# A change to a kernel

A Trainium2 kernel in raw Bass. Each change is traced through the code before it is run; then its result is given, and at the end why.

## The inputs

From the reference program:

~~~python
D_MODEL = 1024
BATCH = 1
SEQ = 256
DEPTH = 1
GLA_HEADS = 4
GLA_DK = 64
GLA_DV = 128
GLA_LOWRANK = 16
GLA_TAU = 16.0
GLA_CHUNK = 64
MOBA_HEADS = 8
MOBA_DH = 64
MOBA_BLOCK = 256
MOBA_TOPK = 3
MOBA_QCHUNK = 128
REL_BUCKETS = 32
REL_MAX_DIST = 128
MEM_LEN = 256
MEM_HEADS = 4
MEM_DH = 128
N_GROUPS = 4
EXPERTS_PER_GROUP = 8
N_EXPERTS = N_GROUPS * EXPERTS_PER_GROUP
TOPK_IN_GROUP = 2
D_EXPERT = 512
MOE_BLOCK = 128
EPS = 1e-6
GLA_QK = GLA_HEADS * GLA_DK
GLA_V = GLA_HEADS * GLA_DV
MOBA_W = MOBA_HEADS * MOBA_DH
MEM_W = MEM_HEADS * MEM_DH
IN_SPLITS = (GLA_QK, GLA_QK, GLA_V, GLA_V, GLA_LOWRANK, MOBA_W, MOBA_W, MOBA_W, D_MODEL, D_MODEL)
D_IN = sum(IN_SPLITS)
SPLIT_POINTS = tuple(sum(IN_SPLITS[:i + 1]) for i in range(len(IN_SPLITS) - 1))
DEPTH_2 = 2
DIFF_HEADS = 4
DIFF_HEAD_DIM = 64
DIFF_WIDTH = DIFF_HEADS * 2 * DIFF_HEAD_DIM
SB_HEADS = 8
SB_HEAD_DIM = 64
SB_WIDTH = SB_HEADS * SB_HEAD_DIM
IN_COLS = 3 * DIFF_WIDTH + 3 * SB_WIDTH + 2 * D_MODEL
def setup_inputs(seed=0):
    out = dict(first_inputs(seed))
    for name, value in second_inputs(seed + 1).items():
        if name != "x":
            out[name + "_2"] = value
    return out
def setup_inputs(seed=0):
    import zlib
    import numpy as np
    out = dict(_drawn_inputs(seed))
    spreads = {}
    factors = {'g_mem': 4.167,
     'g_cross': 3.888,
     'b_gate_2': 8.0,
     'diff_subln_2': 4.814,
     'norm_ffn_2': 3.074,
     'norm_final_2': 8.043,
     'g_moe': 3.242,
     'b_router_group': 8.0,
     'b_router_expert': 3.523}
    for name, (base, spread) in spreads.items():
        noise = np.random.default_rng([zlib.crc32(name.encode()), seed]).standard_normal(out[name].shape)
        drawn = base * np.exp(spread * noise) if base else spread * noise
        out[name] = __import__('jax').numpy.asarray(drawn.astype(out[name].dtype))
    for name, factor in factors.items():
        out[name] = (out[name] * factor).astype(out[name].dtype)
    return out
~~~

## The kernel

This version passes the check below. Parts that the changes do not touch are left out, as marked.

~~~python
import math
from contextlib import ExitStack
import concourse.bass as bass
import numpy as np
from concourse import mybir
F32 = mybir.dt.float32
F32R = mybir.dt.float32r
BF16 = mybir.dt.bfloat16
I32 = mybir.dt.int32
U32 = mybir.dt.uint32
ALU = mybir.AluOpType
ACT = mybir.ActivationFunctionType
AX = mybir.AxisListType.X
P = 128
T = 256
TB = T // P
D = 1024
KT = D // P
EPS = 1e-6
BIG = 1.0e30
HALF = 512
NE = 32
PAIRS = NE // 2
# ... lines 24 to 28 left out
RING = 6
# ... lines 30 to 37 left out
ROWS = {}
# ... lines 39 to 42 left out
    ROWS[_name] = (_n, _k)
    _n += _k
NROWS = _n
# ... lines 46 to 49 left out
        at, n = table[name]
# ... lines 51 to 83 left out
def group_plan():
# ... lines 85 to 97 left out
    g += ["n_cross", "cq0", "cq1"] + [f"cs{h}" for h in range(4)]
    g += ["ct0", "ct1", "co0", "ct2", "co1", "ct3", "co2", "co3"]
# ... lines 100 to 108 stand in the diff
            if h in (0, 2, 4):
                s += [f"bz{h + 2}", f"bz{h + 3}"]
# ... lines 111 to 117 left out
        s += [f"pa{i}" for i in range(4)] + [f"pb{i}" for i in range(4)] + [f"ou{i}" for i in range(4)]
        s += ["n_ffn"]
# ... lines 120 to 126 stand in the diff
    for name in first:
        plan[name] = (bank, use[bank])
# ... lines 129 to 149 left out
RAW = 2
assert len(FIRST_CHUNKS) % RAW == 0 and len(LAYER_CHUNKS) % RAW == 0
GROUPS = 3 * PAIRS
CHUNK = {}
LAST_GROUP = {}
for _i, (_name, _g) in enumerate(FIRST_CHUNKS):
    CHUNK[_name] = (_i % RAW, _i // RAW)
    LAST_GROUP[_name] = _g
for _l in range(LAYERS):
    for _i, (_name, _g) in enumerate(LAYER_CHUNKS):
        CHUNK[f"{_name}.{_l}"] = (_i % RAW, len(FIRST_CHUNKS) // RAW + _l * len(LAYER_CHUNKS) // RAW + _i // RAW)
# ... lines 161 to 167 stand in the diff
        def sb(name, shape, dt=F32):
            return ctx.enter_context(nc.sbuf_tensor(name, shape, dt))
        def sem(name):
            return ctx.enter_context(nc.semaphore(name))
        tail = sb("tail", [P, 2048])
        xres = sb("xres", [P, KT, T])
        hn = sb("hn", [P, KT, T])
        ca = sb("ca", [P, CA_W])
        cb = sb("cb", [P, CB_W])
        gcol = sb("gcol", [P, 128])
        SQ = sb("SQ", [P, 2048])
        TMP = sb("TMP", [P, 1536])
        sm = sb("sm", [P, 96])
        cnt = sb("cnt", [P, 1], I32)
        with ExitStack() as over:
            hx, G, SZ, KV, ring = (over.enter_context(nc.sbuf_tensor(n, [P, w], F32)) for n, w in (
# ... lines 184 to 193 left out
        parts = sb("parts", [P, 4, 4096], F32R)
        ps = [ctx.enter_context(nc.psum_tensor(f"bank{i}", [P, HALF], F32)) for i in range(8)]
        hankel_dram = nc.dram_tensor("hankel_rows", (8, 384), F32, kind="Internal").ap()
        def view(t, at, *dims):
            n = int(np.prod(dims))
            v = t[:, at:at + n]
            if len(dims) == 2:
                return v.rearrange("p (a b) -> p a b", b=dims[1])
            if len(dims) == 3:
                return v.rearrange("p (a b c) -> p a b c", b=dims[1], c=dims[2])
            return v
        def const(tile, table, name):
            at, n = table[name]
# ... lines 207 to 213 stand in the diff
        wide = [ring[:, s, :].rearrange("p (k n) -> p k n", k=8) for s in range(RING)]
        tall = [ring[:, s, :].rearrange("p (k n) -> p k n", k=4) for s in range(RING)]
        tail_w = view(tail, 0, 2, 1024)
        stores = ((ring[:, 2], ring[:, 3]), (ring[:, 4], ring[:, 5]), (ring[:, 0], ring[:, 1]), (hx[:, :], SZ[:, :]))
        def piece(store, j):
            return stores[store][j // 2][:, 2048 * (j % 2):2048 * (j % 2) + 2048]
# ... lines 220 to 223 left out
        hn_parts = (hnr[:, 0], hnr[:, 1])
        z_parts = (view(SKr, 2048, KT, T), view(SKr, 0, KT, T))
# ... lines 226 to 232 stand in the diff
        hankel = view(SZ, 2048, 8, T)
        rev, buckets, urow = G[:, 0:128], G[0:32, 128:512], G[0:8, 512:896]
        relb = G[0:32, 896:904]
        grows = G[0:NROWS, 1024:1152]
        bias = view(tail, 0, 8, T)
# ... lines 238 to 255 left out
        qc, oc = view(G, 0, 4, T), view(G, 1024, 4, T)
        cprob = [view(G, at, TB, T) for at in (2048, 2560, 4096, 4608)]
# ... lines 258 to 264 stand in the diff
        lg = view(KV, 1348, TB, 36)
        gu, y = SQ[:, 0:HALF], SQ[:, HALF:D]
        rt = SQ[:, 1024:1324]
        zero = SQ[:, 1324:1644].bitcast(BF16)
# ... lines 269 to 275 left out
        dq, dk, dv = view(G, 0, 4, T), view(G, 1024, 4, T), view(G, 2048, TB, HALF)
# ... lines 277 to 283 left out
        y_out = view(G, 0, TB, D)
        bank_full = [sem(f"bank_full{i}") for i in range(8)]
        bank_free = [sem(f"bank_free{i}") for i in range(8)]
        slot_landed = [sem(f"slot_landed{i}") for i in range(RAW)]
        store_landed = [sem(f"store_landed{i}") for i in range(4)]
        over_landed = [sem(f"over_landed{i}") for i in range(3)]
        tail_landed, const_in, rows_in, mem_in, x_in, bias_in, small_in, router_in, cb_in, lam_in = (
            sem(n) for n in ("tail_landed", "const_in", "rows_in", "mem_in", "x_in", "bias_in", "small_in",
                             "router_in", "cb_in", "lam_in"))
        urow_masked, urow_stored, hankel_in = sem("urow_masked"), sem("urow_stored"), sem("hankel_in")
        high_made, low_made, down_used = sem("high_parts_made"), sem("low_parts_made"), sem("down_chunk_used")
# ... lines 295 to 300 stand in the diff
        gla_softplus, gla_diffs, gla_exps, gla_scaled = (sem(n) for n in ("gla_softplus", "gla_diffs", "gla_exps", "gla_scaled"))
        hsq_ready, og_ready, merged_ready = sem("hsq_ready"), sem("og_ready"), sem("merged_ready")
        logit_ready, exp_ready, prob_ready = sem("logit_ready"), sem("exp_ready"), sem("prob_ready")
        z_sig, rotated = sem("z_sigmoid"), sem("rotated")
        route_diff, route_exp, mask_ready, keys_ready, count_ready = (sem(n) for n in (
            "route_diff", "route_exp", "mask_ready", "keys_ready", "count_ready"))
        blank, passed, iota_moved = sem("blank"), sem("passed"), sem("iota_moved")
        sb_logs, sb_rem, sb_exp, sb_prob = (sem(n) for n in ("sb_logs", "sb_rem", "sb_exp", "sb_prob"))
# ... lines 309 to 314 left out
        def b(name):
            return ps[PLAN[name][0]]
        def full(eng, name):
            eng.wait_ge(bank_full[PLAN[name][0]], PLAN[name][1] + 1)
# ... lines 319 to 323 left out
        def emptied(eng, name):
            eng.wait_ge(bank_free[PLAN[name][0]], PLAN[name][1] + 1)
        def freed(ins, name):
            ins.then_inc(bank_free[PLAN[name][0]], 1)
        def used(eng, name):
            if name.startswith("down"):
                eng.wait_ge(down_used, 5 * int(name[-1]) + int(name[4]) + 1)
            else:
# ... lines 332 to 338 stand in the diff
            w_in, w_in2 = a["w_in"][0], a["w_in_2"]
            sp.dma_start(ca[:, :], a["consts"][:, 0:CA_W]).then_inc(const_in, 16)
            sp.dma_start(grows, a["gains"]).then_inc(rows_in, 16)
            sp.dma_start(mem_tok, a["mem"][0].rearrange("(t p) n -> p t n", p=P)).then_inc(mem_in, 16)
            sp.dma_start(x_tok, a["x"][0].rearrange("(t p) n -> p t n", p=P)).then_inc(x_in, 16)
            sp.dma_start(relb, a["rel_bias"][:, :]).then_inc(bias_in, 16)
            sp.dma_start(rev, a["consts"][:, CA_W + CB_W:CA_W + CB_W + 128]).then_inc(bias_in, 16)
            sp.dma_start(buckets, a["consts"][0:32, CA_W + CB_W + 128:CA_W + CB_W + 512]).then_inc(bias_in, 16)
            def cols(w, at, n=HALF):
# ... lines 348 to 356 stand in the diff
                before = ALL_CHUNKS[i - RAW] if i >= RAW else None
                if before in SPLIT:
                    sp.wait_ge(low_made, 2 * SPLIT.index(before) + 2)
# ... lines 360 to 362 left out
            for i, (name, _) in enumerate(FIRST_CHUNKS):
                slot = i % RAW
# ... lines 365 to 371 left out
                elif name in ("ckv_k", "ckv_v"):
                    fetch(slot, wide[slot], cols(a["w_ckv"][0], HALF * (name == "ckv_v")), 8)
                elif name == "cq":
# ... lines 375 to 381 stand in the diff
                        w, k = (a["w_exp_gate"], a["w_exp_up"])[j // 2][0], 4
                        src = w[2 * pair + j % 2].rearrange("(p k) n -> p k n", p=P)[:, 4 * part_of:4 * part_of + 4]
# ... lines 384 to 390 stand in the diff
            used(sp, "out1")
            fill(0, 1, 1, store_landed[1])
            fill(1, 0, 3, store_landed[3])
# ... lines 394 to 402 stand in the diff
                o = moe_sems[1]
                sp.wait_ge(m["used"], GROUPS)
                for j in range(3):
                    fill(0, j, j, over_landed[j])
                with sp.Fori(1, OVER_PASSES * PAIRS) as i:
                    for j in range(3):
                        sp.wait_ge(o["used"], i * 3 + (j - 2))
                        fill(i % PAIRS, j, j, over_landed[j])
                sp.wait_ge(o["used"], OVER_PASSES * GROUPS)
            sp.wait_ge(m["used"], GROUPS - 1)
            for l in range(LAYERS):
                off2 = dict(dq=0, dk=512, dv=1024, sq=1536, sk=2048, sv=2560, ga0=3072, ga1=3584, gb0=4096, gb1=4608)
                for i, (name, _) in enumerate(LAYER_CHUNKS):
                    slot = i % RAW
# ... lines 417 to 423 stand in the diff
                        fetch(slot, tall[slot], rows4(a["w_o_sb_2"][l]), 4)
                    elif name in ("out0", "out1"):
# ... lines 426 to 454 left out
        def _(pe):
# ... lines 456 to 473 left out
            def split_tile(chunk, src, name, mt, fresh=None):
                half = mt % 2
                if half == 0:
                    room(pe, name)
                for k in range(KT):
                    ready(chunk, k)
                    if fresh and k % 2 == 0:
                        pe.wait_ge(fresh[0], fresh[1] + k // 2 + 1)
                    for i, (ws, xs) in enumerate(PASSES):
                        m = mm(b(name)[:, T * half:T * half + T], part(chunk, ws)[:, k, P * mt:P * mt + P], src[xs][:, k, :],
                               start=k == 0 and i == 0, stop=k == KT - 1 and i == 2)
                if half:
                    fin(m, name)
            def split_f(chunk, src, names, fresh=None):
                for j, name in enumerate(names):
                    split_tile(chunk, src, name, 2 * j, fresh if j == 0 else None)
                    split_tile(chunk, src, name, 2 * j + 1)
# ... lines 491 to 512 left out
            def norm_sum(name):
                n = NORMS.index(name)
                room(pe, name)
                sqv = view(SQ, 0, KT, T)
                for k in range(KT):
                    if k % 2 == 0:
                        pe.wait_ge(sq_ready, 4 * n + k // 2 + 1)
                    m = mm(b(name)[:, 0:T], ones, sqv[:, k, :], start=k == 0, stop=k == KT - 1)
                fin(m, name)
            def to_features(src, names, skip_room=False):
                for j, name in enumerate(names):
                    room(pe, name)
                    for kk in range(2):
                        for tb in range(TB):
                            m = tr(b(name)[:, kk * T + tb * P:kk * T + tb * P + P],
                                   src[:, tb, (2 * j + kk) * P:(2 * j + kk + 1) * P], ident)
                    fin(m, name)
# ... lines 530 to 754 left out
            fin(m, "rank")
# ... lines 756 to 763 stand in the diff
                    for tb in range(TB):
                        m = mm(ps[2][:, 2 * SLOTS * k:2 * SLOTS * (k + 1)], htok[:, tb, P * k:P * k + P], sel[:, tb, :],
# ... lines 766 to 780 stand in the diff
                            w = piece(store_of(h), c)
# ... lines 782 to 803 stand in the diff
                        at = D * (kk % 2) + HALF * half
                        m = mm(ps[3][SLOTS * c:SLOTS * (c + 1), :], hidT[:, kk, SLOTS * e:SLOTS * (e + 1)],
                               w[:, at:at + HALF], start=kk == 0, stop=kk == 3)
                m.then_inc(s["used"], 1)
            s = moe_sems[0]
# ... lines 809 to 820 stand in the diff
                    pe.wait_ge(blank, q + 2)
                    gather(o, q * (PAIRS + 1))
                    with pe.Fori(0, PAIRS) as p:
                        n = q * PAIRS + p
                        pair(o, n, q * (PAIRS + 1) + p, lambda j: j, lambda j: pe.wait_ge(over_landed[j], n * 64 + 64))
                    pe.wait_ge(o["y_out"], q * PAIRS + (PAIRS + 1))
# ... lines 827 to 843 stand in the diff
                for i, (t, name) in enumerate(((dq, "rq"), (dk, "rk"))):
# ... lines 845 to 848 left out
                pe.wait_ge(hn_split, 4 * SPLIT_NORMS.index("n_attn" + x) + 4)
# ... lines 850 to 953 left out
        def _(act):
            A = nc.scalar.activation
            chain = [0]
            def link(ins):
                chain[0] += 1
                ins.then_inc(act_chain, 1)
                act.wait_ge(act_chain, chain[0])
# ... lines 961 to 967 left out
            def take(name, dst, scale=1.0, func=ACT.Copy):
                full(act, name)
                n = dst.shape[-1] if len(dst.shape) == 3 else None
                src = b(name)[:, :] if n is None else b(name)[:, :].rearrange("p (a b) -> p a b", b=n)
                freed(A(dst, src, func, scale=scale), name)
            def take_permuted(name, dst, k, part_of):
                n = HALF // k
                full(act, name)
                freed(A(dst.rearrange("t (k p) -> t p k", k=k)[:, n * part_of:n * part_of + n, :],
                        b(name)[:, :].rearrange("t (p k) -> t p k", k=k), ACT.Copy), name)
            def two(t, j):
# ... lines 979 to 986 stand in the diff
                    if beside:
# ... lines 988 to 996 stand in the diff
                    freed(A(hroot[:, 2 * i:2 * i + 2, :], b(name)[:, :].rearrange("p (a b) -> p a b", b=T), ACT.Sqrt,
                            bias=eps_col, scale=1.0 / P), name)
            for j in range(4):
                take(f"mt{j}", two(mem_f, j))
# ... lines 1001 to 1009 stand in the diff
                      ACT.Copy).then_inc(high_made, 1)
            def hn_highs(name, tiles=range(4)):
                for j in tiles:
                    act.wait_ge(h_ready, 8 * NORMS.index(name) + 2 * j + 2)
                    A(two(hn_parts[0], j), two(hn, j), ACT.Copy).then_inc(hn_high, 1)
            def z_highs(n):
                for j in range(4):
                    act.wait_ge(merged_ready, 4 * n + j + 1)
# ... lines 1018 to 1023 stand in the diff
            norm_root("n_mix")
            hn_highs("n_mix")
# ... lines 1026 to 1093 left out
            def cross_exp(h):
# ... lines 1095 to 1097 left out
                for tb in range(TB):
                    last = A(cprob[h][:, tb, :], b(f"cs{h}")[:, T * tb:T * tb + T], ACT.Exp, bias=nm(i, tb),
                             scale=P ** -0.5, accum_out=sums(i, tb))
# ... lines 1101 to 1109 left out
            A(e4, d4, ACT.Exp).then_inc(route_exp, 1)
            act.wait_ge(route_diff, 2)
            A(ex2, dm, ACT.Exp).then_inc(route_exp, 1)
            for j in range(4):
                take_permuted(f"ht{j}", htok[:, j // 2, :], 8, j % 2)
# ... lines 1115 to 1125 stand in the diff
                A(y, ps[3][:, :], ACT.Copy).then_inc(s["y_out"], 1)
# ... lines 1127 to 1163 stand in the diff
                    causal_exp(i0 + h, [p1[h % 2], p2[h % 2]])
                def sb_exps(h):
                    for i in (h, h + 1):
                        full(act, f"bz{i}{x}")
                        last = A(stick[i % 4], b(f"bz{i}{x}")[:, 0:384], ACT.Abs, scale=64 ** -0.5)
                    link(last)
                    for i in (h, h + 1):
                        last = A(stick[i % 4], stick[i % 4], ACT.Exp, scale=-1.0)
# ... lines 1172 to 1247 left out
        def _(dve):
            v = nc.vector
            chain = [0]
            def link(ins):
                chain[0] += 1
                ins.then_inc(dve_chain, 1)
                dve.wait_ge(dve_chain, chain[0])
            def two(t, j):
                return t[:, 2 * j:2 * j + 2, :]
            def src_of(name, dst):
                return b(name)[:, :] if len(dst.shape) == 2 else b(name)[:, :].rearrange("p (a b) -> p a b", b=dst.shape[-1])
            def take(name, dst):
                full(dve, name)
                freed(v.tensor_copy(dst, src_of(name, dst)), name)
# ... lines 1262 to 1264 left out
            def residual(names, at=0):
                for j, name in enumerate(names, at):
                    full(dve, name)
                    freed(v.tensor_tensor(two(xres, j), src_of(name, two(xres, j)), two(xres, j), ALU.add), name)
            def norm_apply(name, src, dst, row, at=0):
                emptied(dve, name)
                link(v.reciprocal(root, root))
                for k in range(KT):
                    v.scalar_tensor_tensor(dst[:, k, :], src[:, k, :], gain(row, at + k), root, ALU.mult, ALU.mult).then_inc(h_ready, 1)
                    if name in SPLIT_NORMS and k >= 3 and k % 2:
                        hn_low(name, k // 2 - 1)
                if name in SPLIT_NORMS:
                    hn_low(name, 3)
            def hn_low(name, j):
                dve.wait_ge(hn_high, 4 * SPLIT_NORMS.index(name) + j + 1)
                v.tensor_tensor(two(hn_parts[1], j), two(hn, j), two(hn_parts[0], j).bitcast(F32), ALU.subtract).then_inc(hn_split, 1)
            def gain_apply(row, at, j, ready=h_ready):
                for k in (2 * j, 2 * j + 1):
                    v.tensor_scalar(hn[:, k, :], xres[:, k, :], gain(row, at + k), None, ALU.mult).then_inc(ready, 1)
            def over_tiles(t):
                return t.rearrange("p (a c) -> p a c", a=1).to_broadcast([P, 2, T])
            def low(chunk, halves=(0, 1)):
                r = SPLIT.index(chunk)
                for i in halves:
                    dve.wait_ge(high_made, 2 * r + i + 1)
# ... lines 1290 to 1295 stand in the diff
            freed(v.tensor_copy(gcol[:, 0:NROWS], b("gains")[:, 0:NROWS]), "gains")
# ... lines 1297 to 1302 stand in the diff
            freed(v.tensor_copy(urow[:, 0:T], b("bucket")[0:8, 0:T]), "bucket")
            for j in range(4):
# ... lines 1305 to 1314 left out
            for t in range(2):
                last = v.tensor_scalar(za[:, t, :], b("alpha")[:, T * t:T * t + T], gain("b_alpha", t), None, ALU.add)
# ... lines 1317 to 1432 left out
            def xg_low(l, j):
                dve.wait_ge(xg_high, 4 * l + j + 1)
                v.tensor_tensor(two(z_parts[1], j), two(hn, j), two(z_parts[0], j).bitcast(F32), ALU.subtract).then_inc(xg_split, 1)
# ... lines 1436 to 1552 left out
            v.memset(y, 0.0).then_inc(moe_sems[0]["y_out"], 1)
# ... lines 1554 to 1563 left out
            v.tensor_scalar(key, key, -1.0, None, ALU.add).then_inc(count_ready, 1)
            dve.wait_ge(count_ready, 1)
            def select(s, e):
                for tb in range(TB):
# ... lines 1568 to 1587 stand in the diff
                                ALU.mult).then_inc(s["hidT_out"], 1)
# ... lines 1589 to 1595 stand in the diff
                v.memset(sm[:, 1:2], 0.0).then_inc(o["y_out"], 1)
                with dve.Fori(0, OVER_PASSES) as q:
                    dve.wait_ge(passed, q + 1)
                    v.memset(selT, 0.0).then_inc(blank, 1)
                    v.tensor_scalar(iota, iota, float(SLOTS), None, ALU.add).then_inc(iota_moved, 1)
                    dve.wait_ge(iota_moved, q + 1)
# ... lines 1602 to 1614 stand in the diff
            v.reduce_sum(lam_s, lamt[:, 0:8:2, :], AX).then_inc(lam_sums, 1)
            for l in range(LAYERS):
# ... lines 1617 to 1644 stand in the diff
                take_scaled("dk1" + x, two(dk, 1), over_tiles(root))
                if l == 0:
# ... lines 1647 to 1656 left out
                    link(v.tensor_tensor(tt, tt, cosT.rearrange("p (a b) -> p a b", a=1).to_broadcast([P, 2, T]), ALU.mult))
                    v.tensor_tensor(tt, tt, tmp, ALU.add).then_inc(rotated, 1)
# ... lines 1659 to 1664 stand in the diff
                        full(dve, name)
                        freed(v.scalar_tensor_tensor(p, b(name)[:, 0:384], 64 ** -0.5, causal, ALU.mult, ALU.add), name)
                        emptied(dve, name)
                        last = maxima(i0 + h, 2 * j, p)
                    last.then_inc(logit_ready, 1)
                def diff_norm(h):
# ... lines 1671 to 1674 left out
                    for j, (at, to) in enumerate(((0, P), (P, 384))):
                        last = v.tensor_scalar(p2[h % 2][:, at:to], p2[h % 2][:, at:to], recs(i, 2 + j), None, ALU.mult)
                    link(last)
                    for j, (at, to) in enumerate(((0, P), (P, 384))):
                        last = v.scalar_tensor_tensor(p1[h % 2][:, at:to], p1[h % 2][:, at:to], recs(i, j), p2[h % 2][:, at:to],
# ... lines 1680 to 1791 left out
~~~

## The check

Each version is built for the chip and then run in the instruction-level simulator with its race detector on. The run must end, and the outputs must be finite and agree with the reference within bounds. A version can fail by a data race, a semaphore race, a deadlock, NaN or inf, wrong values, a read of memory that it has not written, or a refusal by the build. The simulator fills memory that was never written with NaN and refuses most reads of bytes that still belong to an earlier tile.

## Change 1, to the kernel above

~~~diff
--- before.py
+++ after.py
@@ -100,9 +100,10 @@
     g += [f"cw{i}" for i in range(4)]
     g += ["n_moe", "routeT", "route"] + [f"ht{i}" for i in range(4)] + ["rank"]
     first = list(g)
-    second = [f"at{i}" for i in range(4)] + ["n_final"]
+    second = []
     for l in range(LAYERS):
-        s = ["n_attn", "dq0", "dq1", "dk0", "dk1", "rq0", "rq1", "rk0", "rk1", "dv0", "dv1", "ds0", "de0",
+        s = ["n_attn", "dq0", "dq1", "dk0", "dk1"] if l else ["dq0", "n_attn", "dq1", "dk0", "dk1", "n_final"]
+        s += ["rq0", "rq1", "rk0", "rk1", "dv0", "dv1", "ds0", "de0",
              "sq0", "sq1", "dt0", "ds1", "de1", "sk0", "sk1", "do0", "dt1", "ds2", "de2", "sv0", "sv1", "do1",
              "dt2", "ds3", "de3", "bz0", "bz1", "ga0", "do2", "dt3", "ba0", "ga1", "do3"]
         for h in range(8):
@@ -120,7 +121,7 @@
         for j in range(11):
             s += [f"fg{j}", f"fu{j}"]
         s += [f"fo{i}" for i in range(4)]
-        second += [f"{n}.{l}" for n in s]
+        second += [n if n == "n_final" else f"{n}.{l}" for n in s]
     second += ["n_last"] + [f"yt{i}" for i in range(4)]
     plan, use = {}, [0] * 8
     bank = 0
@@ -161,7 +162,7 @@
         LAST_GROUP[f"{_name}.{_l}"] = f"{_g}.{_l}"
 ALL_CHUNKS = list(CHUNK)
 SPLIT = [n for n in ALL_CHUNKS if not n.startswith(("ckv", "proj", "cq", "co"))]
-NORMS = ["n_mem", "n_mix", "n_cross", "n_moe", "n_final", "n_attn.0", "n_ffn.0", "n_attn.1", "n_ffn.1", "n_last"]
+NORMS = ["n_mem", "n_mix", "n_cross", "n_moe", "n_attn.0", "n_final", "n_ffn.0", "n_attn.1", "n_ffn.1", "n_last"]
 SPLIT_NORMS = ["n_mix", "n_attn.0", "n_ffn.0", "n_attn.1", "n_ffn.1"]
 def build(nc, a, out):
     with ExitStack() as ctx:
@@ -207,7 +208,8 @@
             return tile[:, at:at + n]
         ident, later, earlier, ones, m64, iota, i100 = (const(ca, CA, n) for n in CA)
         rope, cosT, sinT, causal, strict = (const(cb, CB, n) for n in CB)
-        eps_col = sm[:, 0:1]
+        eps_col, eps2_col = sm[:, 0:1], sm[:, 92:93]
+        both_gains, both_weight = gcol[:, NROWS:NROWS + 8], sm[:, 76:84]
         def gain(name, k):
             at, n = ROWS[name]
             return gcol[:, at + k:at + k + 1]
@@ -226,7 +228,7 @@
         hid_parts = (view(Gr, 0, FT, T), view(SKr, 0, FT, T))
         hid_raw = [view(TMP, 512 * i, 2, T) for i in range(3)]
         root = TMP[:, 0:T]
-        ffn_root = SQ[:, 1024:1280]
+        ffn_root, final_root = SQ[:, 1024:1280], SQ[:, 0:256]
         mem_tok = hn[:, :, :].rearrange("p a b -> p (a b)").rearrange("p (a b) -> p a b", a=2)
         x_tok = view(G, 4096, 2, 1024)
         mem_f, mem_n = view(SZ, 0, KT, T), view(G, 2048, KT, T)
@@ -258,7 +260,6 @@
         cprobT = [view(G, 3072 + 512 * i, HALF) for i in range(2)]
         htok = view(G, 0, TB, D)
         xe = view(G, 2048, KT, 2 * SLOTS)
-        acc_sb = view(G, 4096, TB, D)
         sel, selw = view(KV, 0, TB, 2 * SLOTS), view(KV, 128, TB, P)
         selT, gsil, hidT = KV[:, 384:640], view(KV, 640, 4, 2 * SLOTS), view(KV, 896, 4, 2 * SLOTS)
         key, wgt, msk = view(KV, 1152, TB, KEYS), view(KV, 1220, TB, NE), view(KV, 1284, TB, NE)
@@ -295,6 +296,8 @@
         hn_high, hn_split, z_high, z_split = sem("hn_high"), sem("hn_split"), sem("z_high"), sem("z_split")
         hid_high, hid_split = sem("hid_high"), sem("hid_split")
         hid_silu, hid_scaled = sem("hid_silu"), sem("hid_scaled")
+        last_landed = [sem(f"last_down_landed{i}") for i in range(2)]
+        first_landed, weight_ready, weight_root = sem("first_half_landed"), sem("weight_ready"), sem("weight_root")
         xg_ready, xg_high, xg_split = sem("x_by_gain"), sem("x_by_gain_high"), sem("x_by_gain_split")
         dve_chain, act_chain = sem("dve_chain"), sem("act_chain")
         eps_ready, sq_ready, h_ready = sem("eps_ready"), sem("sq_ready"), sem("h_ready")
@@ -332,7 +335,8 @@
                 full(eng, LAST_GROUP[name])
         def landed(eng, name):
             slot, use = CHUNK[name]
-            eng.wait_ge(slot_landed[slot], 32 * (use + 1))
+            short = 16 if (slot, use) >= CHUNK["dq.0"] and slot == CHUNK["dq.0"][0] else 0
+            eng.wait_ge(slot_landed[slot], 32 * (use + 1) - short)
         block = ctx.enter_context(nc.Block())
         @block.sync
         def _(sp):
@@ -348,9 +352,9 @@
                 return w[:, at:at + n].rearrange("(k p) n -> p k n", p=P)
             def rows4(w, at=0):
                 return w[at:at + 512, :].rearrange("(k p) n -> p k n", p=P)
-            def fetch(slot, dst, src, k):
+            def fetch(slot, dst, src, k, first=None):
                 h = k // 2
-                sp.dma_start(dst[:, 0:h], src[:, 0:h]).then_inc(slot_landed[slot], 16)
+                sp.dma_start(dst[:, 0:h], src[:, 0:h]).then_inc(first or slot_landed[slot], 16)
                 sp.dma_start(dst[:, h:k], src[:, h:k]).then_inc(slot_landed[slot], 16)
             def released(name):
                 i = ALL_CHUNKS.index(name)
@@ -375,7 +379,7 @@
                     fetch(slot, wide[slot], cols(a["w_cq"][0], 0), 8)
                 else:
                     fetch(slot, tall[slot], rows4(a["w_co"][0]), 4)
-            def fill(pair, part_of, store, landed_sem):
+            def fill(pair, part_of, store, landed_sem, late_sem=None):
                 gate_up, down = part_of < 2, part_of == 2
                 for j in range(4):
                     if gate_up:
@@ -384,7 +388,8 @@
                     else:
                         w, k = a["w_exp_down"][0], 2
                         src = w[2 * pair + j % 2].rearrange("(p k) n -> p k n", p=P)[:, 2 * (j // 2):2 * (j // 2) + 2]
-                    sp.dma_start(piece(store, j).rearrange("p (k n) -> p k n", k=k), src).then_inc(landed_sem, 16)
+                    done = late_sem if late_sem and j > 1 else landed_sem
+                    sp.dma_start(piece(store, j).rearrange("p (k n) -> p k n", k=k), src).then_inc(done, 16)
             m = moe_sems[0]
             used(sp, "out0")
             fill(0, 0, 0, store_landed[0])
@@ -394,9 +399,11 @@
             used(sp, "cq")
             used(sp, "co")
             fill(0, 2, 2, store_landed[2])
-            for g in range(4, GROUPS):
+            for g in range(4, GROUPS - 1):
                 sp.wait_ge(m["used"], g - 3)
                 fill(g // 3, g % 3, g % 4, store_landed[g % 4])
+            sp.wait_ge(m["used"], GROUPS - 4)
+            fill(PAIRS - 1, 2, 3, *last_landed)
             sp.wait_ge(count_ready, 1)
             most = sp.value_load(cnt[0:1, 0:1], min_val=0, max_val=T)
             with sp.If(most > SLOTS):
@@ -417,7 +424,7 @@
                     if l or i >= RAW:
                         released(f"{name}.{l}")
                     if name in off2:
-                        fetch(slot, wide[slot], cols(w_in2[l], off2[name]), 8)
+                        fetch(slot, wide[slot], cols(w_in2[l], off2[name]), 8, first_landed if (l, name) == (0, "dq") else None)
                     elif name == "proj_diff":
                         fetch(slot, tall[slot], rows4(a["w_o_diff_2"][l]), 4)
                     elif name == "proj_sb":
@@ -756,8 +763,6 @@
             for bank in range(8):
                 pe.wait_ge(bank_free[bank], BEFORE_EXPERTS[bank])
             pe.wait_ge(blank, 1)
-            for i in range(4):
-                mm(ps[4 + i][:, :], zero[0:P, 0:P], zero[:, P:P + HALF], start=True, stop=False, skip_group_check=True)
             def gather(s, n):
                 pe.wait_ge(s["sel_made"], 4 * n + 4)
                 for k in range(KT):
@@ -766,15 +771,28 @@
                                start=tb == 0, stop=tb == TB - 1)
                 m.then_inc(s["gather_done"], 1)
             def combine():
-                for tb in range(TB):
+                for c in range(4):
                     for half in range(2):
-                        r = 64 * half
-                        m = mm(ps[4 + 2 * tb + half][:, :], selT[r:r + 64, P * tb:P * tb + P], y[r:r + 64, :],
+                        r, ft = 64 * half, 4 * half + c
+                        m = mm(ps[4 + ft // 2][:, T * (ft % 2):T * (ft % 2) + T], y[r:r + 64, P * c:P * c + P], selT[r:r + 64, :],
                                start=False, stop=False, skip_group_check=True)
                 return m
-            def pair(s, n, g, store_of, landed_of):
+            def start_from_residual():
+                for ft in range(KT):
+                    mm(ps[4 + ft // 2][:, T * (ft % 2):T * (ft % 2) + T], ident, xres[:, ft, :], start=ft % 2 == 0, stop=False,
+                       skip_group_check=True)
+            def turn_weights(s, n):
+                pe.wait_ge(s["selw_made"], 4 * n + 4)
+                for tb in range(TB):
+                    m = tr(ps[3][:, P * tb:P * tb + P], selw[:, tb, :], ident)
+                m.then_inc(s["selT_done"], 1)
+            def pair(s, n, g, store_of, landed_of, first=False, last=False):
                 pe.wait_ge(s["xe_out"], g + 1)
                 for h in range(2):
+                    if h == 1 and last:
+                        pe.wait_ge(s["y_out"], n + 1)
+                        combine()
+                        turn_weights(s, n)
                     landed_of(h)
                     for k in range(4):
                         for c in range(4):
@@ -782,22 +800,26 @@
                             m = mm(ps[0][SLOTS * c:SLOTS * (c + 1), :], xe[:, 4 * h + k, SLOTS * (c % 2):SLOTS * (c % 2 + 1)],
                                    w[:, HALF * k:HALF * k + HALF], start=h == 0 and k == 0, stop=h == 1 and k == 3)
                     m.then_inc(s["used"], 1)
-                pe.wait_ge(s["y_out"], n + 1)
-                combine()
-                gather(s, g + 1)
-                pe.wait_ge(s["selw_made"], 4 * n + 4)
-                for tb in range(TB):
-                    m = tr(ps[3][:, P * tb:P * tb + P], selw[:, tb, :], ident)
-                m.then_inc(s["selT_done"], 1)
+                if not last:
+                    if first:
+                        start_from_residual()
+                    else:
+                        pe.wait_ge(s["y_out"], n + 1)
+                        combine()
+                    gather(s, g + 1)
+                    turn_weights(s, n)
                 pe.wait_ge(s["gu_a"], n + 1)
                 pe.wait_ge(s["gu_d"], n + 1)
                 for kk in range(4):
                     m = tr(ps[1][:, P * kk:P * kk + P], gu[:, P * kk:P * kk + P], ident)
                 m.then_inc(s["guT_done"], 1)
-                landed_of(2)
                 pe.wait_ge(s["selT_out"], n + 1)
                 pe.wait_ge(s["hidT_out"], n + 1)
+                if not last:
+                    landed_of(2)
                 for kk in range(4):
+                    if last and kk % 2 == 0:
+                        pe.wait_ge(last_landed[kk // 2], 32)
                     for c in range(4):
                         half, e = c // 2, c % 2
                         w = piece(store_of(2), e + 2 * (kk // 2))
@@ -809,12 +831,12 @@
             gather(s, 0)
             for p in range(PAIRS):
                 pair(s, p, p, lambda j: (3 * p + j) % 4,
-                     lambda j: pe.wait_ge(store_landed[(3 * p + j) % 4], 64 * ((3 * p + j) // 4 + 1)))
+                     lambda j: pe.wait_ge(store_landed[(3 * p + j) % 4], 64 * ((3 * p + j) // 4 + 1)),
+                     p == 0, p == PAIRS - 1)
+            pe.wait_ge(count_ready, 1)
+            most = pe.value_load(cnt[0:1, 0:1], min_val=0, max_val=T)
             pe.wait_ge(s["y_out"], PAIRS + 1)
             combine().then_inc(passed, 1)
-            pe.wait_ge(s["xe_out"], PAIRS + 1)
-            pe.wait_ge(count_ready, 1)
-            most = pe.value_load(cnt[0:1, 0:1], min_val=0, max_val=T)
             with pe.If(most > SLOTS):
                 o = moe_sems[1]
                 with pe.Fori(0, OVER_PASSES) as q:
@@ -827,17 +849,21 @@
                     combine().then_inc(passed, 1)
                     pe.wait_ge(o["xe_out"], (q + 1) * (PAIRS + 1))
             for i in range(4):
-                m = mm(ps[4 + i][:, :], zero[0:P, 0:P], zero[:, P:P + HALF], start=False, stop=True, skip_group_check=True)
+                m = mm(ps[4 + i][:, 0:1], zero[0:P, 0:P], zero[:, P:P + 1], start=False, stop=True, skip_group_check=True)
                 fin(m, f"acc{i}")
-            for i in range(4):
-                emptied(pe, f"acc{i}")
-            to_features(acc_sb, [f"at{j}" for j in range(4)])
-            norm_sum("n_final")
             for l in range(LAYERS):
                 x = f".{l}"
-                norm_sum("n_attn" + x)
-                split_f("dq" + x, z_parts, ["dq0" + x, "dq1" + x], (xg_split, 4 * l))
+                if l:
+                    norm_sum("n_attn" + x)
+                    split_f("dq" + x, z_parts, ["dq0" + x, "dq1" + x], (xg_split, 4 * l))
+                else:
+                    split_f("dq" + x, z_parts, ["dq0" + x], (xg_split, 4 * l))
+                    norm_sum("n_attn" + x)
+                    split_tile("dq" + x, z_parts, "dq1" + x, 2)
+                    split_tile("dq" + x, z_parts, "dq1" + x, 3)
                 split_f("dk" + x, z_parts, ["dk0" + x, "dk1" + x])
+                if l == 0:
+                    norm_sum("n_final")
                 for name in ("dq0", "dq1", "dk0", "dk1"):
                     emptied(pe, name + x)
                 pe.wait_ge(cb_in, 16)
@@ -979,8 +1005,6 @@
                 return t[:, 2 * j:2 * j + 2, :]
             def norm_squares(name, src, made=None, beside=None):
                 for j in range(4):
-                    if name == "n_attn.0":
-                        act.wait_ge(h_ready, 8 * NORMS.index("n_final") + 2 * j + 2)
                     if made:
                         emptied(act, made[j])
                     A(two(view(SQ, 0, KT, T), j), two(src, j), ACT.Square).then_inc(sq_ready, 1)
@@ -988,9 +1012,10 @@
                         beside(j)
             def norm_root(name):
                 full(act, name)
-                if NORMS.index(name):
+                if NORMS.index(name) and name != "n_final":
                     act.wait_ge(h_ready, 8 * NORMS.index(name))
-                freed(A(ffn_root if name.startswith("n_ffn") else root, b(name)[:, 0:T], ACT.Sqrt, bias=eps_col, scale=1.0 / D), name)
+                to = ffn_root if name.startswith("n_ffn") else final_root if name == "n_final" else root
+                freed(A(to, b(name)[:, 0:T], ACT.Sqrt, bias=eps2_col if name == "n_attn.0" else eps_col, scale=1.0 / D), name)
             def head_roots(names):
                 for i, name in enumerate(names):
                     full(act, name)
@@ -1001,9 +1026,7 @@
             def high(chunk, halves=(0, 1)):
                 r = SPLIT.index(chunk)
                 landed(act, chunk)
-                if chunk in ("dq.0", "dk.0"):
-                    full(act, "acc3")
-                elif r >= 2:
+                if r >= 2 and chunk not in ("dq.0", "dk.0"):
                     used(act, SPLIT[r - 2])
                 for i in halves:
                     A(parts[:, 2 * (r % 2), 2048 * i:2048 * i + 2048], ring[:, CHUNK[chunk][0], 2048 * i:2048 * i + 2048],
@@ -1018,6 +1041,8 @@
                     A(two(z_parts[0], j), two(z1, j), ACT.Copy).then_inc(z_high, 1)
             norm_squares("n_mem", mem_f, [f"mt{j}" for j in range(4)])
             norm_root("n_mem")
+            act.wait_ge(weight_ready, 1)
+            A(both_weight, both_weight, ACT.Sqrt, bias=eps_col).then_inc(weight_root, 1)
             norm_squares("n_mix", xres, [f"xt{j}" for j in range(4)])
             take("kc0", two(kc, 0))
             take("kc1", two(kc, 1))
@@ -1115,11 +1140,12 @@
             def take_gather(s, g):
                 act.wait_ge(s["gather_done"], g + 1)
                 A(xe, ps[2][:, :].rearrange("p (a b) -> p a b", b=2 * SLOTS), ACT.Copy).then_inc(s["xe_out"], 1)
-            def act_pair(s, n, g):
+            def act_pair(s, n, g, last=False):
                 act.wait_ge(s["used"], n * 3 + 2)
                 A(gu[0:64, :].rearrange("s (k p) -> s p k", k=4), ps[0][0:64, :].rearrange("s (p k) -> s p k", k=4),
                   ACT.Copy).then_inc(s["gu_a"], 1)
-                take_gather(s, g + 1)
+                if not last:
+                    take_gather(s, g + 1)
                 act.wait_ge(s["guT_done"], n + 1)
                 A(gsil, ps[1][:, :].rearrange("p (k u s) -> p k u s", k=4, u=2)[:, :, 0, :], ACT.Silu).then_inc(s["silu_made"], 1)
                 act.wait_ge(s["used"], n * 3 + 3)
@@ -1127,37 +1153,51 @@
             s = moe_sems[0]
             take_gather(s, 0)
             for p in range(PAIRS):
-                act_pair(s, p, p)
-            act.wait_ge(count_ready, 1)
-            most = act.value_load(cnt[0:1, 0:1], min_val=0, max_val=T)
+                if p == PAIRS - 1:
+                    act.wait_ge(count_ready, 1)
+                    most = act.value_load(cnt[0:1, 0:1], min_val=0, max_val=T)
+                act_pair(s, p, p, p == PAIRS - 1)
             with act.If(most > SLOTS):
                 o = moe_sems[1]
                 with act.Fori(0, OVER_PASSES) as q:
                     take_gather(o, q * (PAIRS + 1))
                     with act.Fori(0, PAIRS) as p:
                         act_pair(o, q * PAIRS + p, q * (PAIRS + 1) + p)
-            for i in range(2):
-                take(f"acc{i}", acc_sb[:, 0, HALF * i:HALF * i + HALF])
-            norm_squares("n_final", xres, [f"at{j}" for j in range(4)])
-            norm_root("n_final")
-            high("dq.0", [0])
+            high("dq.0", [1])
+            act.wait_ge(weight_root, 1)
+            for j in range(4):
+                full(act, f"acc{j}")
+                for half in range(2):
+                    last = A(z_parts[0][:, 2 * j + half, :], b(f"acc{j}")[:, T * half:T * half + T], ACT.Copy,
+                             scale=both_gains[:, 2 * j + half:2 * j + half + 1])
+                last.then_inc(xg_high, 1)
+            for j in range(4):
+                act.wait_ge(xg_split, j + 1)
+                for half in range(2):
+                    last = A(SQ[:, T * (2 * j + half):T * (2 * j + half) + T], b(f"acc{j}")[:, T * half:T * half + T], ACT.Square,
+                             scale=both_weight[:, 2 * j + half:2 * j + half + 1])
+                last.then_inc(sq_ready, 1)
+            high("dk.0")
             for l in range(LAYERS):
                 x = f".{l}"
                 def xg_highs(j):
-                    act.wait_ge(xg_ready, 8 * l + 2 * j + 2)
+                    act.wait_ge(xg_ready, 8 * (l - 1) + 2 * j + 2)
                     A(two(z_parts[0], j), two(hn, j), ACT.Copy).then_inc(xg_high, 1)
-                norm_squares("n_attn" + x, xres, [f"fo{j}.{l - 1}" for j in range(4)] if l else None, xg_highs)
+                if l:
+                    norm_squares("n_attn" + x, xres, [f"fo{j}.{l - 1}" for j in range(4)], xg_highs)
+                norm_root("n_attn" + x)
                 if l == 0:
-                    high("dq.0", [1])
-                norm_root("n_attn" + x)
+                    for j in range(4):
+                        emptied(act, f"acc{j}")
+                    norm_squares("n_final", xres)
                 hn_highs("n_attn" + x)
-                if l == 0:
-                    high("dk.0")
                 if l == 0:
                     act.wait_ge(lam_sums, 1)
                     A(lam_e, lam_s, ACT.Exp).then_inc(lam_exps, 1)
                 for i, t, after in (("dq", dq, "dv"), ("dk", dk, "sq")):
                     emptied(act, i + "1" + x)
+                    if l == 0 and i == "dk":
+                        norm_root("n_final")
                     high(after + x)
                 i0 = 12 + 4 * l
                 def diff_exp(h):
@@ -1290,6 +1330,7 @@
                     at = slice(2048 * i, 2048 * i + 2048)
                     v.tensor_tensor(parts[:, 2 * (r % 2) + 1, at], ring[:, CHUNK[chunk][0], at],
                                     parts[:, 2 * (r % 2), at].bitcast(F32), ALU.subtract).then_inc(low_made, 1)
+            v.memset(eps2_col, EPS * EPS)
             v.memset(eps_col, EPS).then_inc(eps_ready, 1)
             v.memset(urow, -BIG).then_inc(urow_masked, 1)
             full(dve, "gains")
@@ -1297,6 +1338,12 @@
             for j in range(4):
                 take(f"xt{j}", two(xres, j))
             emptied(dve, "gains")
+            def gains_of(row):
+                at, n = ROWS[row]
+                return gcol[:, at:at + n]
+            first_attn = gains_of("norm_attn_2")[:, 0:8]
+            v.tensor_tensor(both_gains, gains_of("g_final"), first_attn, ALU.mult)
+            v.tensor_tensor(both_weight, gains_of("g_final"), gains_of("g_final"), ALU.mult).then_inc(weight_ready, 1)
             norm_apply("n_mem", mem_f, mem_n, "g_mem")
             full(dve, "bucket")
             dve.wait_ge(urow_masked, 1)
@@ -1568,20 +1615,25 @@
                     for j in range(2):
                         v.tensor_scalar(sel[:, tb, SLOTS * j:SLOTS * (j + 1)], iota[:, 0:SLOTS], key[:, tb, bass.ds(e + j, 1)], None,
                                         ALU.is_equal).then_inc(s["sel_made"], 1)
-            def dve_pair(s, n, g, p):
+            def dve_pair(s, n, g, p, last=False):
                 twice = iota[:, 0:SLOTS].rearrange("p (a i) -> p a i", a=1).to_broadcast([P, 2, SLOTS])
                 for tb in range(TB):
                     for j in range(2):
                         v.tensor_scalar(selw[:, tb, :].rearrange("p (h e i) -> p e h i", h=2, e=2)[:, j], twice,
                                         key[:, tb, bass.ds(2 * p + j, 1)], wgt[:, tb, bass.ds(2 * p + j, 1)],
                                         ALU.is_equal, ALU.mult).then_inc(s["selw_made"], 1)
-                dve.wait_ge(s["gather_done"], g + 1)
-                select(s, 2 * p + 2)
+                if last:
+                    dve.wait_ge(s["selT_done"], n + 1)
+                    v.tensor_copy(selT, ps[3][:, 0:T]).then_inc(s["selT_out"], 1)
+                else:
+                    dve.wait_ge(s["gather_done"], g + 1)
+                    select(s, 2 * p + 2)
                 dve.wait_ge(s["used"], n * 3 + 2)
                 v.tensor_copy(gu[64:128, :].rearrange("s (k p) -> s p k", k=4),
                               ps[0][64:128, :].rearrange("s (p k) -> s p k", k=4)).then_inc(s["gu_d"], 1)
-                dve.wait_ge(s["selT_done"], n + 1)
-                v.tensor_copy(selT, ps[3][:, 0:T]).then_inc(s["selT_out"], 1)
+                if not last:
+                    dve.wait_ge(s["selT_done"], n + 1)
+                    v.tensor_copy(selT, ps[3][:, 0:T]).then_inc(s["selT_out"], 1)
                 dve.wait_ge(s["guT_done"], n + 1)
                 dve.wait_ge(s["silu_made"], n + 1)
                 v.tensor_tensor(hidT, ps[1][:, :].rearrange("p (k u s) -> p k u s", k=4, u=2)[:, :, 1, :], gsil,
@@ -1589,7 +1641,7 @@
             s = moe_sems[0]
             select(s, 0)
             for p in range(PAIRS):
-                dve_pair(s, p, p, p)
+                dve_pair(s, p, p, p, p == PAIRS - 1)
             most = dve.value_load(cnt[0:1, 0:1], min_val=0, max_val=T)
             with dve.If(most > SLOTS):
                 o = moe_sems[1]
@@ -1602,13 +1654,20 @@
                     select(o, 0)
                     with dve.Fori(0, PAIRS) as p:
                         dve_pair(o, q * PAIRS + p, q * (PAIRS + 1) + p, p)
-            for i in range(2):
-                take(f"acc{2 + i}", acc_sb[:, 1, HALF * i:HALF * i + HALF])
-            residual([f"at{j}" for j in range(4)])
+            dve.wait_ge(first_landed, 16)
+            v.tensor_copy(parts[:, 2 * (SPLIT.index("dq.0") % 2), 0:2048], ring[:, CHUNK["dq.0"][0], 0:2048]).then_inc(high_made, 1)
+            low("dq.0")
             for j in range(4):
-                emptied(dve, f"at{j}")
-            norm_apply("n_final", xres, xres, "g_final")
-            dve.wait_ge(h_ready, 8 * NORMS.index("n_final") + 8)
+                dve.wait_ge(xg_high, j + 1)
+                for half in range(2):
+                    last = v.scalar_tensor_tensor(z_parts[1][:, 2 * j + half, :], b(f"acc{j}")[:, T * half:T * half + T],
+                                                  both_gains[:, 2 * j + half:2 * j + half + 1],
+                                                  z_parts[0][:, 2 * j + half, :].bitcast(F32), ALU.mult, ALU.subtract)
+                last.then_inc(xg_split, 1)
+            for j in range(4):
+                dve.wait_ge(sq_ready, 4 * NORMS.index("n_attn.0") + j + 1)
+                take(f"acc{j}", two(xres, j))
+            low("dk.0")
             dve.wait_ge(lam_in, 16)
             lp = lamt.rearrange("p (a b) c -> p a b c", b=2)
             link(v.tensor_tensor(lamt[:, 0:8:2, :], lamt[:, 0:8:2, :], lamt[:, 1:8:2, :], ALU.mult))
@@ -1617,28 +1676,27 @@
                 x = f".{l}"
                 lam_init = 0.8 - 0.6 * math.exp(-0.3 * l)
                 name = "n_attn" + x
-                for j in range(4):
-                    if l:
+                if l:
+                    for j in range(4):
                         residual([f"fo{j}.0"], j)
                         emptied(dve, f"fo{j}.0")
-                    gain_apply("norm_attn_2", 8 * l, j, xg_ready)
-                    if l == 0 and j == 1:
-                        low("dq.0", [0])
-                    if j:
-                        xg_low(l, j - 1)
-                xg_low(l, 3)
-                if l == 0:
-                    low("dq.0", [1])
+                        gain_apply("norm_attn_2", 8 * l, j, xg_ready)
+                        if j:
+                            xg_low(l, j - 1)
+                    xg_low(l, 3)
                 emptied(dve, name)
                 link(v.reciprocal(root, root))
                 for j in range(4):
-                    v.tensor_tensor(two(hn, j), two(hn, j), over_tiles(root), ALU.mult).then_inc(h_ready, 2)
+                    if l:
+                        v.tensor_tensor(two(hn, j), two(hn, j), over_tiles(root), ALU.mult).then_inc(h_ready, 2)
+                    else:
+                        for k in (2 * j, 2 * j + 1):
+                            v.scalar_tensor_tensor(hn[:, k, :], xres[:, k, :], both_gains[:, k:k + 1], root,
+                                                   ALU.mult, ALU.mult).then_inc(h_ready, 1)
                     if j:
                         hn_low(name, j - 1)
                 hn_low(name, 3)
                 take_scaled("dq0" + x, two(dq, 0), over_tiles(root))
-                if l == 0:
-                    low("dk.0")
                 take_scaled("dq1" + x, two(dq, 1), over_tiles(root))
                 low("dv" + x)
                 take_scaled("dk0" + x, two(dk, 0), over_tiles(root))
@@ -1659,6 +1717,12 @@
                 low("sq" + x)
                 take("dv0" + x, dv[:, 0, :])
                 take("dv1" + x, dv[:, 1, :])
+                if l == 0:
+                    emptied(dve, "n_final")
+                    link(v.reciprocal(final_root, final_root))
+                    for k in range(KT):
+                        v.scalar_tensor_tensor(xres[:, k, :], xres[:, k, :], gain("g_final", k), final_root,
+                                               ALU.mult, ALU.mult).then_inc(h_ready, 1)
                 i0 = 12 + 4 * l
                 def diff_logits(h):
                     for j, (p, name) in enumerate(((p1[h % 2], f"ds{h}{x}"), (p2[h % 2], f"de{h}{x}"))):
~~~

### Trace

1. The hunks in order.
- Plan: `at*` goes; layer 0 starts `dq0, n_attn, dq1, dk0, dk1, n_final`. `NORMS` swaps `n_final` and `n_attn.0`.
- New columns: `eps2_col` sm[92], `both_weight` sm[76:84], `both_gains` gcol[NROWS:+8]; `final_root` SQ[0:256]; `acc_sb` goes.
- New semaphores `last_landed`, `first_landed`, `weight_ready`, `weight_root`; `landed` asks 16 less on dq.0's slot.
- SP: the first half of dq.0 signals `first_landed`; the last down fill signals `last_landed`.
- PE: banks 4-7 start from `xres` and `combine` writes features; the last pair is reordered; the order of dq0, n_attn and n_final changes.
- ACT: `high("dq.0", [1])`, z parts and squares come straight from banks 4-7; two `used` waits go.
- DVE: gain products, `selT` earlier in the last pair, half 0 of dq.0 copied on DVE, z low parts, takes of acc, n_final scaling later.

2. Do banks 4-7 start correctly? `start=ft % 2 == 0`: ft=0 clears bank 4's bits and writes columns 0-255; ft=1 finds bits clear in 256-511 and overwrites, as the Trainium skill's PSUM page states for a matmul without the first flag. ft=6, 7 do the same in bank 7. The final matmul adds zero to one column. This closes.

3. Does `combine` keep layout and row tiles apart? c=0: half 0 gives ft 0, bank 4; half 1 gives ft 4, bank 6. c=3: banks 5 and 7. Rows 0-63 and 64-127 of the array never share a bank. `y[r:r+64]` holds features 512*half onward, so ft = 4*half + c is right.

4. Pair 0 no longer waits `y_out` >= 1. Is `memset(y)` ordered before ACT's write of y? ACT waits `used` 3; PE raises it after `hidT_out` 1, which DVE raises after the memset in its FIFO. Pair 1 waits `y_out` 2, pair 15 waits 16. Closed by `hidT_out`.

5. Last pair, n=15. PE waits `y_out` 16, combines with the old selT, then transposes selw into bank 3; `selT_done` 16 lets DVE overwrite selT. The combine precedes it on PE. Down matmuls into bank 3 wait `selT_out` 16. Gathers are numbered 0 to 15, and ACT and DVE skip the seventeenth together. No wait is left without its increment.

6. Last down fill: pieces 0, 1 give `last_landed[0]` 32; pieces 2, 3 give `[1]` 32. kk=0,1 reads pieces e, kk=2,3 reads e+2, with waits at kk=0 and 2. Issue still waits `used` 44 = g-3 for g=47. Closed.

7. dq.0's slot: only the second DMA adds 16 at that use, so 32*(use+1)-16 is its total, and later uses stay 16 short. DVE's `first_landed` 16 covers the first half exactly.

8. The arithmetic. Two norms in a row give x*g*g2 over sqrt(mean(x²g²) + eps*(mean(x²)+eps)), which is sqrt(mean(x²(g²+eps)) + eps²). `both_weight` becomes sqrt(g²+eps) and `eps2_col` holds EPS*EPS. The values agree. `weight_ready` and `weight_root` order the writes. Whether sm[76:84] or the gcol columns meet another user is in lines left out.

9. Banks 4-7 read by two engines: for j=0 ACT reads and raises `xg_high` 1; DVE reads and raises `xg_split` 1; ACT squares and raises `sq_ready`; DVE waits 4*4+1=17 and takes. j=3 likewise ends at 20. The two engines never read one bank together. Closed.

10. h_ready: ACT's n_attn.0 root waits 32; DVE adds 8 for hn (to 40), then 8 for xres (to 48), and n_ffn.0, index 6, waits 48. `hn_highs` waits 34 to 40. xg counts: layer 1 waits `xg_ready` 8*(1-1)+2 and `xg_split` from 5. Consistent.

11. Does the new order deadlock? PE needs dq.0's parts and `xg_split`, which neither ACT nor DVE holds behind a PE result later than acc3. ACT's n_final root comes after `emptied` dk1; PE sums n_final before it waits for dk1's release. DVE scales xres after dv1, behind `emptied(n_final)`. No cycle in the printed lines.

12. Removed `used` waits for dq.0 and dk.0: both engines have waited `used` 3*15+2=47 of the pairs, so every earlier PE read of the parts is past, and groups 45 and 46 also.

13. Who raises `high_made` for dq.0, with r its index in SPLIT? DVE: `v.tensor_copy(parts[...0:2048], ring[...]).then_inc(high_made, 1)`. ACT: `high("dq.0", [1])`, with `.then_inc(high_made, 1)`. The base is 2r. Then DVE's `low("dq.0")` waits 2r+1 for half 0 and 2r+2 for half 1. Is one increment ordered before the other? DVE's copy follows `first_landed`; ACT's follows its last y copy and `slot_landed`. No line joins DVE's copy to ACT's copy. The value 2r+1 can come from ACT's half 1 or from DVE's half 0.

14. What does that allow? If ACT is first, DVE passes 2r+1 while its own copy of half 0 is in flight, and the subtraction reads `parts` half 0. The skill's Vector engine page says program order does not make a read after write on one engine safe without a semaphore. ACT usually comes later, since its y copy follows the down matmuls, but this is timing and not order. Half 1 is safe: 2r+2 needs both. Half 0's wait is ambiguous, and unordered increments from two engines meet one threshold.

15. Weighing: PSUM starts, pair order, counts and algebra hold. The standing fault is `high_made` raised by two unordered engines with an intermediate wait at 2r+1. It exists on every schedule as an ambiguous wait; the stale read it permits is only possible. The forecast is a semaphore race at DVE's `low("dq.0")`, with some chance that the detector accepts the schedule that occurs.

Verdict before the run: it fails with a semaphore race (chance of passing: 32 in 100).

### Result

The version failed with a semaphore race.

~~~text
SemaphoreRace: Activation (I-10883) increments semaphore 138:high_parts_made from 25 to 26 and is not ordered after DVE (I-12516)'s wait for it >= 25, which can be met by DVE (I-12514) (incremented it to 25) and also by this update: on hardware the wait may pass after either.
~~~

## Trying a fix

Step 13 found this. With r=12, the DVE wait is 2r+1=25. I-12514 is DVE's half-0 copy, I-12516 is the wait in low("dq.0"), and Activation's I-10883 is the half-1 copy. ACT must wait for DVE's increment, so the value 25 belongs to half 0.

~~~diff
--- before.py
+++ after.py
@@ -1164,4 +1164,5 @@
                     with act.Fori(0, PAIRS) as p:
                         act_pair(o, q * PAIRS + p, q * (PAIRS + 1) + p)
+            act.wait_ge(high_made, 2 * SPLIT.index("dq.0") + 1)
             high("dq.0", [1])
             act.wait_ge(weight_root, 1)
~~~

ACT's increment to 26 now follows the increment to 25 that DVE's wait counted, so the two cannot be exchanged. DVE's copy needs only first_landed and earlier pair results, none behind ACT's new wait, so no cycle arises. Later counts stay the same. The main risk is a second fault hidden behind this one, in the reused columns or in layer 0's new order. Chance of passing: 77 in 100.

The patched version passed the check.

The run confirms that the one added wait is enough for the check; the patched version was not run on a chip. The patch cures the fault: 2r+1 now always stands for DVE's finished half 0. It gives up the overlap of the two copies, since ACT's half 1 starts after DVE's. A semaphore of its own for DVE's half, with the later counts on `high_made` kept right, would be another place to mend.

## Why change 1 failed

A wait for at least a count is sound when any increment that it did not count is ordered after the wait, or after the increments that it counted. The run's message applies this rule. Before the change ACT made both halves of dq.0, so its program order fixed which half each value stood for.

A chip is exposed too. ACT's copy could finish first if DVE reached or finished its own late, and no printed line orders the two copies. DVE's wait could then pass before its copy of half 0 is complete, and the subtraction could read old bytes; this was not run.

The trace in hindsight. The forecast was right, and steps 13 and 14 decided it.

Steps 1 and 12 are false in one point: "two `used` waits go" and "Removed `used` waits for dq.0 and dk.0". The removed line for these chunks is `full(act, "acc3")`; the `used` branch never applied to them. The conclusion of step 12 stands on `used` 47.

Step 8 left the users of sm[76:84] and the gcol columns to left-out lines. The patched version keeps those columns, as well as the new pair order and counts, so the check found no fault there.

To carry over. When a change splits the production of one chunk between two engines, check every wait on the shared semaphore: where each increment adds 1, as here, each increment that the wait does not count must be ordered after the wait or after the increments that it counts, and an engine reading its own copy still needs a wait or an explicit drain for it.
